# A change to a kernel

A Trainium2 kernel in raw Bass. Each change is traced through the code before it is run; then its result is given, and at the end why.

## The inputs

From the reference program:

~~~python
D_MODEL = 1024
BATCH = 1
SEQ = 256
DEPTH = 2
CONV_DIM = D_MODEL // 2
CONV_WIDTH = 31
POOL_WINDOWS = (2, 4, 8, 16)
N_POOL_GROUPS = len(POOL_WINDOWS)
POOL_DIM = D_MODEL // 2
POOL_GROUP_DIM = POOL_DIM // N_POOL_GROUPS
POOL_GROUP_OUT = D_MODEL // N_POOL_GROUPS
IN_SPLITS = (CONV_DIM, 2 * CONV_DIM, 2 * CONV_DIM + POOL_DIM, 2 * CONV_DIM + POOL_DIM + D_MODEL)
IN_COLS = 2 * CONV_DIM + POOL_DIM + 2 * D_MODEL
D_FF = 2816
N_EXPERTS = 8
TOP_K = 2
D_FF_EXPERT = 3584
RMS_EPS = 1e-6
LN_EPS = 1e-5
kernel_name = "hybrid_conv_pool_gated_moe_trunk"
_drawn_inputs = setup_inputs
def setup_inputs(seed: int = 0) -> dict:
    key = jax.random.key(seed)
    ks = iter(jax.random.split(key, 32))
    n_dense = (DEPTH + 1) // 2
    n_moe = DEPTH // 2
    f32 = jnp.float32
    def nrm(shape, scale):
        return jax.random.normal(next(ks), shape, f32) * scale
    def gain(shape):
        return 1.0 + 0.02 * jax.random.normal(next(ks), shape, f32)
    return {
        "x": nrm((BATCH, SEQ, D_MODEL), 1.0),
        "mix_norm": gain((DEPTH, D_MODEL)),
        "w_in": nrm((DEPTH, D_MODEL, IN_COLS), D_MODEL ** -0.5),
        "conv_dw": nrm((DEPTH, CONV_WIDTH, CONV_DIM), CONV_WIDTH ** -0.5),
        "conv_dw_b": nrm((DEPTH, CONV_DIM), 0.02),
        "conv_ln_g": gain((DEPTH, CONV_DIM)),
        "conv_ln_b": nrm((DEPTH, CONV_DIM), 0.02),
        "w_conv_out": nrm((DEPTH, CONV_DIM, D_MODEL), CONV_DIM ** -0.5),
        "w_pool": nrm((DEPTH, N_POOL_GROUPS, POOL_GROUP_DIM, POOL_GROUP_OUT), POOL_GROUP_DIM ** -0.5),
        "pool_scale": gain((DEPTH, D_MODEL)),
        "w_out": nrm((DEPTH, D_MODEL, D_MODEL), D_MODEL ** -0.5),
        "ffn_norm": gain((DEPTH, D_MODEL)),
        "dense_w_gate": nrm((n_dense, D_MODEL, D_FF), D_MODEL ** -0.5),
        "dense_w_up": nrm((n_dense, D_MODEL, D_FF), D_MODEL ** -0.5),
        "dense_w_down": nrm((n_dense, D_FF, D_MODEL), D_FF ** -0.5),
        "router_w": nrm((n_moe, D_MODEL, N_EXPERTS), D_MODEL ** -0.5),
        "moe_w_gate": nrm((n_moe, N_EXPERTS, D_MODEL, D_FF_EXPERT), D_MODEL ** -0.5),
        "moe_w_up": nrm((n_moe, N_EXPERTS, D_MODEL, D_FF_EXPERT), D_MODEL ** -0.5),
        "moe_w_down": nrm((n_moe, N_EXPERTS, D_FF_EXPERT, D_MODEL), D_FF_EXPERT ** -0.5),
        "final_norm": gain((D_MODEL,)),
    }
def setup_inputs(seed=0):
    import zlib
    import numpy as np
    out = dict(_drawn_inputs(seed))
    spreads = {}
    factors = {}
    for name, (base, spread) in spreads.items():
        noise = np.random.default_rng([zlib.crc32(name.encode()), seed]).standard_normal(out[name].shape)
        drawn = base * np.exp(spread * noise) if base else spread * noise
        out[name] = __import__('jax').numpy.asarray(drawn.astype(out[name].dtype))
    for name, factor in factors.items():
        out[name] = (out[name] * factor).astype(out[name].dtype)
    return out
~~~

## The kernel

This version passes the check below. Parts that the changes do not touch are left out, as marked.

~~~python
from contextlib import ExitStack
import numpy as np
import concourse.bass as bass
from concourse import mybir
ALU = mybir.AluOpType
ACT = mybir.ActivationFunctionType
AX_X = mybir.AxisListType.X
F32 = mybir.dt.float32
F32R = mybir.dt.float32r
I32 = mybir.dt.int32
P = 128
UNIT = 2048
RAW = 7
RMS_EPS, LN_EPS = 1e-6, 1e-5
SPLIT = 3
# ... lines 16 to 21 left out
    def at(self, sem, n):
        per = self.per_item.get(sem.name, 0)
        return n if self.item is None or not per else self.item * per + n
    def next(self, sem, step=1):
        self.n[sem.name] = self.n.get(sem.name, 0) + step
        return self.at(sem, self.n[sem.name])
def trunk_kernel(nc, x, mix_norm, w_in, conv_dw, conv_dw_b, conv_ln_g, conv_ln_b, w_conv_out, w_pool, pool_scale,
                 w_out, ffn_norm, dense_w_gate, dense_w_up, dense_w_down, router_w, moe_w_gate, moe_w_up,
                 moe_w_down, final_norm, out):
    _, S, D = x.shape
    L = w_in.shape[0]
    TAPS, CD = conv_dw.shape[1:]
    GROUPS, GD, GO = w_pool.shape[1:]
    FD = dense_w_gate.shape[2]
    E, _, FE = moe_w_gate.shape[1:]
    TB = S // P
    KD = D // P
    CC = CD // P
    N = 512
    PAD = TAPS - 1
# ... lines 42 to 49 stand in the diff
            first_of[c] = n
            continue
        fresh_one = first_of[c] if c not in last_add else None
        ADDS.append((c, fresh_one, n, last_add.get(c)))
# ... lines 54 to 60 stand in the diff
    k_rows = lambda w: w.rearrange("(k p) n -> p k n", p=P)
    def slab_units(w, c):
        return [(4, N, lambda j=j: k_rows(w)[:, 4 * j:4 * j + 4, c:c + N]) for j in range(2)]
    def row_units(w, r0, blocks):
# ... lines 65 to 77 stand in the diff
        units += [column_unit(w_conv_out[l], 0, c) for c in (0, N)]
        return units + [column_unit(w_out[l], k, c) for k in (0, 4) for c in (0, N)]
    def dense_units():
        g, u, d = dense_w_gate[0], dense_w_up[0], dense_w_down[0]
        units = []
        for c in range(DC):
            units += slab_units(g, c * N) + slab_units(u, c * N)
            if c:
                units += row_units(d, (c - 1) * 4, 4)
# ... lines 87 to 93 stand in the diff
    UI = FC * 6
# ... lines 95 to 98 left out
        units = []
# ... lines 100 to 112 left out
    seldom = [place for turn, place in enumerate(ring_order) if turn not in (0, 4)]
# ... lines 114 to 123 stand in the diff
        last_in[slot] = n
    for slot in range(PLACES):
# ... lines 126 to 130 left out
    with ExitStack() as ctx:
        def sb(name, shape, dt=F32):
            return ctx.enter_context(nc.sbuf_tensor(name, shape, dt))
        def sem(name):
            return ctx.enter_context(nc.semaphore(name))
        vecs = sb("vecs", [P, 56])
# ... lines 137 to 140 left out
        w_hi = sb("w_hi", [P, SPLIT, UNIT], F32R)
        w_lo = sb("w_lo", [P, SPLIT, UNIT], F32R)
        xs = sb("xs", [P, TB, D])
# ... lines 144 to 146 left out
        tokA = sb("tokA", [P, TB, N])
        tokP = sb("tokP", [P, TB, N])
        tap_prod = sb("tap_prod", [P, PRODS, S])
        conv = work[:, 0, :].rearrange("p (c t) -> p c t", c=CC)
# ... lines 151 to 160 left out
        ident = sb("ident", [P, P])
# ... lines 162 to 177 left out
        before = carve(P)
# ... lines 179 to 184 left out
        earlier = carve(E, E)
# ... lines 186 to 195 left out
        vec_rows = work[:, 0, 0:P]
        tap_rows = work[:, 0, P:3 * P].rearrange("p (l c) -> p l c", l=L)
# ... lines 198 to 202 left out
        act_hi = cT_hi[:, :].rearrange("p (b f t) -> p b f t", b=TB, f=4)
        act_lo = cT_lo[:, :].rearrange("p (b f t) -> p b f t", b=TB, f=4)
# ... lines 205 to 207 left out
        tokT_lo = dT_lo[:, :].rearrange("p (k t) -> p k t", k=KD)
# ... lines 209 to 214 stand in the diff
        vecs_landed, taps_landed, rw_landed = sem("vecs_landed"), sem("taps_landed"), sem("rw_landed")
        gain_landed, consts_ready, pool_step = sem("gain_landed"), sem("consts_ready"), sem("pool_step")
        vecT_done, vecs_ready = sem("vecT_done"), sem("vecs_ready")
        tapsT_done, taps_ready = sem("tapsT_done"), sem("taps_ready")
        result_ready, out_stored = sem("result_ready"), sem("out_stored")
        sumsq_ready, meansq_ready, rstd_ready = sem("sumsq_ready"), sem("meansq_ready"), sem("rstd_ready")
        xn_ready, xT_done, hT_hi_ready, hT_ready = sem("xn_ready"), sem("xT_done"), sem("hT_hi_ready"), sem("hT_ready")
        x_ready, dve_step = sem("x_ready"), sem("dve_step")
        left_done = sem("left_done")
        sig_ready, u_ready, p_ready = sem("sig_ready"), sem("u_ready"), sem("p_ready")
        gates_ready, gate_p_scaled = sem("gates_ready"), sem("gate_p_scaled")
        uT_done, uT_ready, conv_step = sem("uT_done"), sem("uT_ready"), sem("conv_step")
        prod_ready, prod_added = sem("prod_ready"), sem("prod_added")
# ... lines 228 to 233 left out
        actT_landed, actT_hi, actT_ready = sem("actT_landed"), sem("actT_hi"), sem("actT_ready")
# ... lines 235 to 261 left out
        MIX0 = MixerBanks((6, 7), (4, 2), (0, 1), (5, 3))
        DENSE = DenseBanks(*MIX0.following())
        MIX1 = MixerBanks(*DENSE.following())
        R_LOW, R_HIGH, R_X0, R_X1 = MIX1.following()
        R_X = R_X0 + R_X1
        assert R_LOW == (0, 1) and R_HIGH == (4, 5) and set(R_X) == {2, 3, 6, 7}
        mT_hi = lambda k: (dT_hi, cT_hi)[k // 4][:, (k % 4) * S:(k % 4 + 1) * S]
        mT_lo = lambda k: (dT_lo, cT_lo)[k // 4][:, (k % 4) * S:(k % 4 + 1) * S]
        V_MIX, V_FFN, V_CB, V_LG, V_LB = 0, 16, 32, 40, 48
        block = ctx.enter_context(nc.Block())
        @block.sync
# ... lines 273 to 282 stand in the diff
                    sp.wait_ge(unit_used, U0 - 2)
                dst = place[slot][:, 0:blocks * width].rearrange("p (k n) -> p k n", k=blocks)
                if isinstance(source, tuple):
# ... lines 286 to 306 stand in the diff
            with sp.Fori(1, E) as i:
# ... lines 308 to 413 left out
        def _(act):
            seen = Seen(PER_ITEM)
            unit = [0]
            def split_to(n):
                while unit[0] < n:
                    u = unit[0]
                    slot, landed, _ = where(u, seen.item is not None)
                    act.wait_ge(raw_landed[slot], seen.at(raw_landed[slot], landed))
                    if u >= SPLIT:
                        act.wait_ge(unit_used, seen.at(unit_used, u - SPLIT + 1))
                    width = unit_width(u)
                    act.activation(w_hi[:, u % SPLIT, 0:width], place[slot][:, 0:width], ACT.Copy).then_inc(hi_ready, 1)
                    unit[0] += 1
            def rstd(b):
                return small[:, 6 + b:7 + b]
# ... lines 429 to 441 stand in the diff
                while prods[0] < len(PRODUCTS) * l + n:
                    c, j = PRODUCTS[prods[0] - len(PRODUCTS) * l]
                    if prods[0] >= PRODS:
                        old_l, old = divmod(prods[0] - PRODS, len(PRODUCTS))
                        act.wait_ge(prod_added, len(ADDS) * old_l + PRODUCT_USED[old])
                    tap = taps[:, l, CC * j + c:CC * j + c + 1]
                    bias = vecs[:, V_CB + CC * l + c:V_CB + CC * l + c + 1] if j == 0 else 0.0
                    act.activation(tap_prod[:, prods[0] % PRODS, :], uT[:, c, j:j + S], ACT.Identity, scale=tap,
                                   bias=bias).then_inc(prod_ready, 1)
                    prods[0] += 1
            def gate_half(done, s, banks):
                dst, c = (gate_c, gate_p)[s // 2], (s % 2) * N
# ... lines 454 to 483 stand in the diff
                    act.activation(uT[:, 2 * i:2 * i + 2, PAD:], bank[M.u[i]][:, :].rearrange("p (c t) -> p c t", c=2),
                                   ACT.Copy).then_inc(uT_ready, 1)
# ... lines 486 to 491 left out
                if l == 0:
# ... lines 493 to 526 stand in the diff
                    act.activation(sq[:, 2 * i * S:2 * (i + 1) * S], work[:, 0, 2 * i * S:2 * (i + 1) * S],
# ... lines 528 to 554 left out
            def hidden_hi(n, dst):
                for b in range(TB):
# ... lines 557 to 569 stand in the diff
                split_to(g + 4)
# ... lines 571 to 577 left out
            for k in (0, 1, 4, 5):
                if k % 2 == 0:
                    act.wait_ge(xT_done, seen.next(xT_done, 1 if k == 0 else 2))
# ... lines 581 to 587 stand in the diff
            act.activation(logT[:, :], bank[0][0:E, 0:S], ACT.Copy).then_inc(logT_ready, 1)
# ... lines 589 to 647 left out
        def _(dve):
# ... lines 649 to 654 left out
                dve.wait_ge(dve_step, steps[0])
# ... lines 656 to 662 stand in the diff
                                      w_hi[:, u % SPLIT, 0:width].bitcast(F32), ALU.subtract).then_inc(lo_ready, 1)
                    unit[0] += 1
            def rstd(b):
                return small[:, 6 + b:7 + b]
# ... lines 667 to 679 stand in the diff
            def conv_step_of(ins, sum_):
                ins.then_inc(conv_step, 1)
# ... lines 682 to 706 stand in the diff
                    part = xs[:, b, h * N:(h + 1) * N]
                    dve.tensor_tensor(part, bank[banks[h][b]][:, :], part, ALU.add).then_inc(x_ready, 1)
            def all_of(unit):
                return lambda: dve.wait_ge(unit_used, seen.at(unit_used, unit))
            def normed_input(U, gain, banks, x_left, x_right):
                x_left()
                split_to(U + 2)
                operand(0, hT_of, hT_rest, gain, banks)
                x_right()
                split_to(U + 3)
# ... lines 717 to 758 stand in the diff
                    dve.tensor_tensor(part, part, bank[M.mean][:, 0:S].unsqueeze(1).to_broadcast([P, 2, S]),
                                      ALU.subtract).then_inc(centred, 1)
# ... lines 761 to 771 left out
                def activated_lo(c):
                    part = slice(c * S, (c + 1) * S)
                    dve.tensor_tensor(cT_lo[:, part], conv[:, c, :], cT_hi[:, part].bitcast(F32), ALU.subtract).then_inc(cT_ready, 1)
                for c in range(CC):
# ... lines 776 to 782 stand in the diff
                        part = gate_p[:, b, h * N:(h + 1) * N]
                        dve.tensor_tensor(part, bank[M.yp[b][h]][:, :], part, ALU.mult).then_inc(yp_merged, 1)
                def merge(h):
# ... lines 786 to 790 left out
                    for b in range(TB):
# ... lines 792 to 804 stand in the diff
                split_to(U + 22)
            def hidden_lo(n, hi, lo):
                for b in range(TB):
# ... lines 808 to 815 stand in the diff
# ... lines 816 to 836 left out
            mixer(1, V, MIX1, lambda: add_to_x(0, DENSE.out, left_half), lambda: add_to_x(1, DENSE.out, all_of(V)))
            add_to_x(0, MIX1.out, all_of(U0 - 1))
            def router_operand(k):
                if k % 2 == 0:
                    dve.wait_ge(xT_done, (2 * L + 1) * KD // 2 + k // 2 + 1)
                g = V_FFN + KD + k
                dve.tensor_scalar(hT[:, k, :], bank[R_X[k // 2]][:, (k % 2) * S:(k % 2 + 1) * S], vecs[:, g:g + 1], None,
                                  ALU.mult).then_inc(routerT_dve, 1)
# ... lines 845 to 857 left out
            def best(values, v, sel):
                step(dve.tensor_reduce(pair[:, v, :], values, AX_X, ALU.max))
                for b in range(TB):
                    ins = dve.scalar_tensor_tensor(route[:, CAND, b, :], values[:, b, :], pair[:, v, b:b + 1], rev[:, b, :],
# ... lines 862 to 897 left out
            for k in range(OVER):
                ins = dve.scalar_tensor_tensor(over_sel[:, k, :], over[:, 1, :], float(k), over[:, 0, :], ALU.is_equal, ALU.mult)
# ... lines 900 to 905 left out
            def overflow_sums(values):
                for k in range(OVER):
                    ins = dve.tensor_tensor(over_part[:, k, :, :], values, over_sel[:, k, :].unsqueeze(1).to_broadcast([P, TB, E]), ALU.mult)
# ... lines 909 to 986 left out
        def _(pe):
            seen = Seen(PER_ITEM)
            def product(dst, a_hi, a_lo, b_hi, b_lo, start, stop):
                nc.tensor.matmul(dst, a_hi, b_hi, start=start, stop=False)
                nc.tensor.matmul(dst, a_hi, b_lo, start=False, stop=False)
# ... lines 992 to 1002 stand in the diff
                                           w_hi[:, s, kk * N:(kk + 1) * N], w_lo[:, s, kk * N:(kk + 1) * N],
# ... lines 1004 to 1007 left out
                    if j == 0 and between is not None:
# ... lines 1009 to 1015 stand in the diff
# ... lines 1016 to 1020 left out
                    last.then_inc(unit_used, 1)
# ... lines 1022 to 1028 stand in the diff
                    if fresh is not None and b == 0:
                        pe.wait_ge(fresh, seen.next(fresh))
                    if amid is not None and n == after:
                        amid()
                    w = slice(kk * N, (kk + 1) * N)
                    last = product(bank[dst[b]][:, :], a_hi(k0 + kk, b), a_lo(k0 + kk, b), w_hi[:, s, w], w_lo[:, s, w],
                                   start and kk == 0, stop and kk == 3)
                last.then_inc(unit_used, 1)
            def transpose_half(source, banks, h):
                for k in range(4 * h, 4 * h + 4):
                    for b in range(TB):
                        last = nc.tensor.transpose(bank[banks[k // 2]][:, (k % 2) * S + b * P:(k % 2) * S + (b + 1) * P],
                                                   source[:, b, k * P:(k + 1) * P], ident[:, :])
                    if k % 2:
                        last.then_inc(xT_done, 1)
            def transpose_x(banks, h):
                pe.wait_ge(x_ready, seen.next(x_ready, TB))
                transpose_half(xs, banks, h)
            def transpose_loaded(h):
                pe.wait_ge(x_landed[h], 16)
                transpose_half(xs, MIX0.x, h)
            def transpose_u(i, banks):
                pe.wait_ge(u_ready, seen.next(u_ready, TB))
                for c in (2 * i, 2 * i + 1):
                    for b in range(TB):
                        last = nc.tensor.transpose(bank[banks[i]][:, (c % 2) * S + b * P:(c % 2) * S + (b + 1) * P],
# ... lines 1055 to 1068 left out
                return [bank[i][:, :] for i in pair]
# ... lines 1070 to 1075 stand in the diff
                pe.wait_ge(gates_ready, seen.next(gates_ready, TB))
                slab(U + 8, hT_hi, hT_lo, low)
                pe.wait_ge(gates_ready, seen.next(gates_ready, TB))
# ... lines 1079 to 1088 stand in the diff
                    for c in range(CC):
                        if c % 2 == 0:
                            pe.wait_ge(centred_sq, seen.next(centred_sq))
                        last = nc.tensor.matmul(bank[M.var][:, 0:S], mean_w[:, :], sq[:, c * S:(c + 1) * S], start=c == 0, stop=c == CC - 1)
# ... lines 1093 to 1099 stand in the diff
                    for g in range(GROUPS):
# ... lines 1101 to 1118 left out
            def hidden_transposes(blocks, n, banks):
                for b in range(blocks):
                    pe.wait_ge(act_ready, seen.next(act_ready))
                    for f in range(n):
                        last = nc.tensor.transpose(bank[banks[b]][:, f * P:(f + 1) * P], tokP[:, b, f * P:(f + 1) * P], ident[:, :])
                    last.then_inc(actT_landed, 1)
            hidden = lambda t: (lambda f, b: t[:, b, f, :])
            pe.wait_ge(vecs_landed, 16 * 5)
            pe.wait_ge(consts_ready, 1)
# ... lines 1128 to 1139 stand in the diff
            down = [(DENSE.out[0][b], DENSE.out[1][b]) for b in range(TB)]
            for c in range(DC + 1):
# ... lines 1142 to 1146 left out
                if c < DC:
                    if c:
                        pe.wait_ge(actT_ready, seen.next(actT_ready, TB))
                    slab(g + 2, hT_hi, hT_lo, high)
# ... lines 1151 to 1171 stand in the diff
            for k in range(KD):
# ... lines 1173 to 1274 left out
~~~

## The check

Each version is built for the chip and then run in the instruction-level simulator with its race detector on. The run must end, and the outputs must be finite and agree with the reference within bounds. A version can fail by a data race, a semaphore race, a deadlock, NaN or inf, wrong values, a read of memory that it has not written, or a refusal by the build. The simulator fills memory that was never written with NaN and refuses most reads of bytes that still belong to an earlier tile.

## Change 1, to the kernel above

~~~diff
--- before.py
+++ after.py
@@ -42,8 +42,15 @@
     WINDOWS = (2, 4, 8, 16)
     REACH = max(WINDOWS)
     PRODS = 6
-    DVE_CHUNKS, ACT_CHUNKS = (0, 2), (1, 3)
-    PRODUCTS = [(c, j) for c in ACT_CHUNKS for j in range(TAPS)]
+    SHARED = 15
+    PRODUCTS = [(1, j) for j in range(TAPS)] + [(3, j) for j in range(SHARED)]
+    DVE_TAPS = [(0, j) for j in range(TAPS)]
+    for j in range(TAPS):
+        DVE_TAPS.append((2, j))
+        if j % 2 and SHARED + j // 2 < TAPS:
+            DVE_TAPS.append((3, SHARED + j // 2))
+    DVE_TAPS.append((3, TAPS - 1))
+    assert sorted(PRODUCTS + DVE_TAPS) == [(c, j) for c in range(4) for j in range(TAPS)]
     ADDS, PRODUCT_USED, first_of, last_add = [], [0] * len(PRODUCTS), {}, {}
     for n, (c, j) in enumerate(PRODUCTS):
         if c not in first_of:
@@ -54,7 +61,7 @@
         last_add[c] = PRODUCT_USED[n] = len(ADDS)
         if fresh_one is not None:
             PRODUCT_USED[fresh_one] = len(ADDS)
-    CONV_STEPS = len(DVE_CHUNKS) * (TAPS + 1)
+    CONV_STEPS = len(DVE_TAPS) + 3
     FC = FE // N
     DC = FD // N
     assert (TB, KD, CC, GROUPS, FC, DC, FD - DC * N) == (2, 8, 4, 4, 7, 5, 256) and L == 2
@@ -65,13 +72,13 @@
         return [(2, D, lambda j=j: k_rows(w)[:, r0 + j:r0 + j + 2, :]) for j in range(0, blocks, 2)]
     def column_unit(w, k, c):
         return (4, N, lambda: k_rows(w)[:, k:k + 4, c:c + N])
-    def paired_units(w, c, d):
-        part = lambda j, c: k_rows(w)[:, 4 * j:4 * j + 4, c:c + N // 2]
-        return [(4, N, (lambda j=j: part(j, c), lambda j=j: part(j, d))) for j in range(2)]
+    def paired_units(w, c):
+        both = w[:, 0:2 * CD].rearrange("(k p) (s n) -> p k s n", p=P, s=2)
+        return [(4, N, lambda j=j: both[:, 4 * j:4 * j + 4, :, c:c + N // 2], 2) for j in range(2)]
     GATES = 3 * CD
     def mixer_units(l):
         w = w_in[l]
-        units = paired_units(w, CD, 0) + paired_units(w, CD + N // 2, N // 2)
+        units = paired_units(w, 0) + paired_units(w, N // 2)
         for c in (GATES, GATES + N, GATES + 2 * N, 2 * CD, GATES + 3 * N):
             units += slab_units(w, c)
         units.append((GROUPS, GO, lambda: w_pool[l].rearrange("g c o -> c g o")))
@@ -87,7 +94,7 @@
         half = [(4, N, (lambda j=j: k_rows(g)[:, 4 * j:4 * j + 4, DC * N:FD],
                         lambda j=j: k_rows(u)[:, 4 * j:4 * j + 4, DC * N:FD])) for j in range(2)]
         last = 4 * (DC - 1)
-        return units + half + [column_unit(d, last, 0)] + row_units(d, 4 * DC, 2) + [column_unit(d, last, N)]
+        return units + half + [column_unit(d, last, c) for c in (0, N)] + row_units(d, 4 * DC, 2)
     MIXER = 2 * 7 + 1 + 2 + 4
     STREAM = mixer_units(0) + dense_units() + mixer_units(1)
     U0 = len(STREAM)
@@ -114,10 +121,18 @@
     rest = [j for j in range(UI) if j not in OFTEN]
     assert len(rest) % len(seldom) == 0
     item_place = [ring_order[OFTEN[j]] if j in OFTEN else seldom[rest.index(j) % len(seldom)] for j in range(UI)]
+    FIRST, PIECES = 2, 4
+    def transfers(n):
+        if n < U0 and isinstance(STREAM[n][2], tuple):
+            return len(STREAM[n][2])
+        return STREAM[n][3] if n < U0 and len(STREAM[n]) == 4 else 1
+    def pieces(n):
+        return n + (PIECES - 1) * min(n, FIRST)
     place_of, landed_at, unit_before, so_far, last_in = [], [], [], [0] * PLACES, [None] * PLACES
     for n in range(U0 + 2 * UI):
         slot = n % RAW if n < U0 else item_place[(n - U0) % UI]
-        so_far[slot] += 32 if n < U0 and isinstance(STREAM[n][2], tuple) else 16
+        if n >= FIRST:
+            so_far[slot] += 16 * transfers(n)
         place_of.append(slot)
         landed_at.append(so_far[slot])
         unit_before.append(last_in[slot])
@@ -209,6 +224,7 @@
         place = [raw[:, i, :] for i in range(RAW)]
         place += [mix[:, 0:UNIT], gates[:, 1, :, :].rearrange("p a d -> p (a d)"), work[:, :, :].rearrange("p b d -> p (b d)")]
         bank = [ctx.enter_context(nc.psum_tensor(f"bank{i}", [P, N], F32)) for i in range(8)]
+        piece_landed = [sem(f"piece_landed{i}") for i in range(FIRST * PIECES)]
         raw_landed = [sem(f"raw_landed{i}") for i in range(PLACES)]
         hi_ready, lo_ready, unit_used = sem("hi_ready"), sem("lo_ready"), sem("unit_used")
         x_landed = [sem(f"x_landed{h}") for h in range(2)]
@@ -273,10 +289,10 @@
         def _(sp):
             seen = Seen(PER_ITEM)
             def load(n, unit):
-                blocks, width, source = unit
+                blocks, width, source = unit[:3]
                 slot, _, before = where(n, seen.item is not None)
                 if before is not None:
-                    sp.wait_ge(lo_ready, seen.at(lo_ready, before + 1))
+                    sp.wait_ge(lo_ready, seen.at(lo_ready, pieces(before + 1)))
                 elif slot == RAW + 2:
                     sp.wait_ge(logitsT_done, 1)
                 elif slot >= RAW:
@@ -286,21 +302,23 @@
                     half = width // 2
                     sp.dma_start(dst[:, :, 0:half], source[0]()).then_inc(raw_landed[slot], 16)
                     sp.dma_start(dst[:, :, half:], source[1]()).then_inc(raw_landed[slot], 16)
+                elif len(unit) == 4:
+                    dst = dst.rearrange("p k (s n) -> p k s n", s=unit[3])
+                    for i in range(unit[3]):
+                        sp.dma_start(dst[:, :, i, :], source()[:, :, i, :]).then_inc(raw_landed[slot], 16)
                 else:
                     sp.dma_start(dst, source()).then_inc(raw_landed[slot], 16)
+            def load_pieces(n, unit):
+                dst = place[n][:, :].rearrange("p (k s n) -> p k s n", k=PIECES, s=unit[3])
+                for k in range(PIECES):
+                    sp.dma_start(dst[:, k, :, :], unit[2]()[:, k, :, :]).then_inc(piece_landed[PIECES * n + k], 16)
             def load_x(h):
                 half = slice(h * N, (h + 1) * N)
                 sp.dma_start(xs[:, :, half], x[0].rearrange("(b p) d -> p b d", p=P)[:, :, half]).then_inc(x_landed[h], 16)
-            rows = 0
-            for v, per in ((mix_norm, KD), (ffn_norm, KD), (conv_dw_b, CC), (conv_ln_g, CC), (conv_ln_b, CC)):
-                sp.dma_start(vec_rows[rows:rows + L * per, :], v.rearrange("l (k p) -> (l k) p", p=P)).then_inc(vecs_landed, 16)
-                rows += L * per
-            load_x(0)
-            load(0, STREAM[0])
-            for l in range(L):
-                sp.dma_start(tap_rows[0:TAPS * CC, l, :], conv_dw[l].rearrange("j (c p) -> (j c) p", p=P)).then_inc(taps_landed, 16)
-            load_x(1)
-            for n, unit in enumerate(STREAM[1:], 1):
+            for n in range(FIRST):
+                load_x(n)
+                load_pieces(n, STREAM[n])
+            for n, unit in enumerate(STREAM[FIRST:], FIRST):
                 load(n, unit)
             for j, unit in enumerate(item_units(0)):
                 load(U0 + j, unit)
@@ -429,13 +447,15 @@
             def sum_of_squares(b):
                 act.activation(junk, xs[:, b, :], ACT.Square, accum_out=small[:, b:b + 1]).then_inc(sumsq_ready, 1)
                 act.wait_ge(sumsq_ready, seen.next(sumsq_ready))
+            def operand_block(k, dst, gain, banks):
+                if k % 2 == 0:
+                    act.wait_ge(xT_done, seen.next(xT_done))
+                scale = 1.0 if gain is None else vecs[:, gain + k:gain + k + 1]
+                act.activation(dst(k), bank[banks[k // 2]][:, (k % 2) * S:(k % 2 + 1) * S], ACT.Copy,
+                               scale=scale).then_inc(hT_hi_ready, 1)
             def operand(h, dst, gain, banks):
                 for k in range(4 * h, 4 * h + 4):
-                    if k % 2 == 0:
-                        act.wait_ge(xT_done, seen.next(xT_done))
-                    scale = 1.0 if gain is None else vecs[:, gain + k:gain + k + 1]
-                    act.activation(dst(k), bank[banks[k // 2]][:, (k % 2) * S:(k % 2 + 1) * S], ACT.Copy,
-                                   scale=scale).then_inc(hT_hi_ready, 1)
+                    operand_block(k, dst, gain, banks)
             hT_of = lambda k: hT_hi[:, k, :]
             prods = [0]
             def tap_products(l, n):
@@ -454,30 +474,43 @@
                 act.wait_ge(unit_used, seen.at(unit_used, done))
                 for b in range(TB):
                     act.activation(dst[:, b, c:c + N], bank[banks[b]][:, :], ACT.Sigmoid, scale=rstd(b)).then_inc(gates_ready, 1)
-            def normed_input(U, gain, banks, x_whole):
+            def normed_input(U, gain, banks):
                 split_to(U + 2)
                 operand(0, hT_of, gain, banks)
                 split_to(U + 3)
-                x_whole()
+                act.wait_ge(x_ready, seen.next(x_ready, 2 * TB))
                 sum_of_squares(0)
                 operand(1, hT_of, gain, banks)
                 sum_of_squares(1)
                 split_to(U + 4)
-            def x_added():
-                act.wait_ge(x_ready, seen.next(x_ready, 2 * TB))
-            def x_loaded():
-                for h in range(2):
-                    act.wait_ge(x_landed[h], 16)
+            def first_input():
+                act.wait_ge(vecT_done, 1)
+                act.activation(vecs[:, :], bank[MIX0.low[0]][:, 0:56], ACT.Copy).then_inc(vecs_ready, 1)
+                act.wait_ge(vecs_ready, 1)
+                for k in range(KD):
+                    operand_block(k, hT_of, V_MIX, MIX0.x)
+                    part = slice((k % PIECES) * N, (k % PIECES + 1) * N)
+                    act.wait_ge(piece_landed[k], 16)
+                    act.activation(w_hi[:, k // PIECES, part], place[k // PIECES][:, part], ACT.Copy).then_inc(hi_ready, 1)
+                unit[0] = FIRST
+                act.wait_ge(consts_ready, 1)
+                sum_of_squares(0)
+                split_to(3)
+                sum_of_squares(1)
                 for i in range(L):
                     act.wait_ge(tapsT_done, i + 1)
                     act.activation(taps[:, i, :], bank[MIX0.high[i]][:, 0:TAPS * CC], ACT.Copy).then_inc(taps_ready, 1)
+                split_to(4)
                 act.wait_ge(taps_ready, L)
             def mixer(l, U, M):
-                normed_input(U, V_MIX + KD * l, M.x, x_added if l else x_loaded)
+                if l:
+                    normed_input(U, V_MIX + KD * l, M.x)
+                else:
+                    first_input()
                 def sigmoid_of_b(i, banks):
                     act.wait_ge(unit_used, seen.at(unit_used, U + 2 + 2 * i))
                     for b in range(TB):
-                        act.activation(tokA[:, b, i * S:(i + 1) * S], bank[banks[b]][:, 0:S], ACT.Sigmoid,
+                        act.activation(tokA[:, b, i * S:(i + 1) * S], bank[banks[b]][:, S:2 * S], ACT.Sigmoid,
                                        scale=rstd(b)).then_inc(sig_ready, 1)
                 def u_columns(i):
                     act.wait_ge(uT_done, seen.next(uT_done))
@@ -493,34 +526,33 @@
                     act.dma_start(row_gain[:, :], pool_scale[0:1, :].to_broadcast([P, D])).then_inc(gain_landed, 16)
                     act.dma_start(rw[:, :, :], router_w[0].rearrange("(k p) e -> p k e", p=P)).then_inc(rw_landed, 16)
                 split_to(U + 6)
-                tap_products(l, 9)
+                tap_products(l, 8)
                 sigmoid_of_b(1, M.high)
                 split_to(U + 7)
                 u_columns(1)
                 tap_products(l, 11)
                 split_to(U + 8)
-                tap_products(l, 17)
+                tap_products(l, 15)
                 gate_half(U + 6, 0, M.low)
                 split_to(U + 9)
-                tap_products(l, 21)
+                tap_products(l, 20)
                 split_to(U + 10)
-                tap_products(l, 28)
+                tap_products(l, 24)
                 gate_half(U + 8, 1, M.high)
                 split_to(U + 11)
-                tap_products(l, 32)
+                tap_products(l, 29)
                 split_to(U + 12)
-                tap_products(l, 39)
+                tap_products(l, 33)
                 gate_half(U + 10, 2, M.low)
                 split_to(U + 13)
-                tap_products(l, 43)
+                tap_products(l, 38)
                 split_to(U + 14)
-                tap_products(l, 50)
+                tap_products(l, 42)
                 act.wait_ge(unit_used, seen.at(unit_used, U + 12))
                 for b in range(TB):
                     act.activation(tokP[:, b, :], bank[M.high[b]][:, :], ACT.Copy, scale=rstd(b)).then_inc(p_ready, 1)
-                tap_products(l, 56)
+                tap_products(l, 46)
                 split_to(U + 15)
-                tap_products(l, len(PRODUCTS))
                 split_to(U + 16)
                 for i in range(2):
                     act.wait_ge(centred, seen.next(centred))
@@ -557,13 +589,15 @@
                     act.wait_ge(actT_landed, seen.next(actT_landed))
                     act.activation(dst[:, b, 0:n, :], bank[DENSE.high[b]][:, 0:n * P].rearrange("p (f t) -> p f t", f=n),
                                    ACT.Copy).then_inc(actT_hi, 1)
-            act.wait_ge(vecT_done, 1)
-            act.activation(vecs[:, :], bank[MIX0.low[0]][:, 0:56], ACT.Copy).then_inc(vecs_ready, 1)
-            act.wait_ge(vecs_ready, 1)
-            act.wait_ge(consts_ready, 1)
+            rows = 0
+            for v, per in ((mix_norm, KD), (ffn_norm, KD), (conv_dw_b, CC), (conv_ln_g, CC), (conv_ln_b, CC)):
+                act.dma_start(vec_rows[rows:rows + L * per, :], v.rearrange("l (k p) -> (l k) p", p=P)).then_inc(vecs_landed, 16)
+                rows += L * per
+            for l in range(L):
+                act.dma_start(tap_rows[0:TAPS * CC, l, :], conv_dw[l].rearrange("j (c p) -> (j c) p", p=P)).then_inc(taps_landed, 16)
             mixer(0, 0, MIX0)
             U = MIXER
-            normed_input(U, V_FFN, DENSE.x, x_added)
+            normed_input(U, V_FFN, DENSE.x)
             act.wait_ge(rstd_ready, seen.next(rstd_ready))
             for c in range(DC + 1):
                 g = U + max(0, 6 * c - 2)
@@ -581,7 +615,7 @@
                 g = V_FFN + KD + k
                 act.activation(hT[:, k, :], bank[R_X[k // 2]][:, (k % 2) * S:(k % 2 + 1) * S], ACT.Copy,
                                scale=vecs[:, g:g + 1]).then_inc(routerT_act, 1)
-            x_added()
+            act.wait_ge(x_ready, seen.next(x_ready, 2 * TB))
             for b in range(TB):
                 sum_of_squares(b)
             act.wait_ge(logitsT_done, 1)
@@ -656,7 +690,7 @@
             def split_to(n):
                 while unit[0] < n:
                     u = unit[0]
-                    dve.wait_ge(hi_ready, seen.at(hi_ready, u + 1))
+                    dve.wait_ge(hi_ready, seen.at(hi_ready, pieces(u + 1)))
                     width = unit_width(u)
                     slot, _, _ = where(u, seen.item is not None)
                     dve.tensor_tensor(w_lo[:, u % SPLIT, 0:width], place[slot][:, 0:width],
@@ -667,13 +701,15 @@
             def mean_squares():
                 dve.wait_ge(sumsq_ready, seen.next(sumsq_ready, TB))
                 dve.tensor_scalar(small[:, 2:4], small[:, 0:2], 1.0 / D, RMS_EPS, ALU.mult, ALU.add).then_inc(meansq_ready, 1)
+            def operand_block(k, hi, lo, gain, banks):
+                src = bank[banks[k // 2]][:, (k % 2) * S:(k % 2 + 1) * S]
+                scale = 1.0 if gain is None else vecs[:, gain + k:gain + k + 1]
+                dve.scalar_tensor_tensor(lo(k), src, scale, hi(k).bitcast(F32), ALU.mult, ALU.subtract).then_inc(hT_ready, 1)
             def operand(h, hi, lo, gain, banks):
                 for k in range(4 * h, 4 * h + 4):
                     if k % 2 == 0:
                         dve.wait_ge(hT_hi_ready, seen.next(hT_hi_ready, 2))
-                    src = bank[banks[k // 2]][:, (k % 2) * S:(k % 2 + 1) * S]
-                    scale = 1.0 if gain is None else vecs[:, gain + k:gain + k + 1]
-                    dve.scalar_tensor_tensor(lo(k), src, scale, hi(k).bitcast(F32), ALU.mult, ALU.subtract).then_inc(hT_ready, 1)
+                    operand_block(k, hi, lo, gain, banks)
             hT_of, hT_rest = (lambda k: hT_hi[:, k, :]), (lambda k: hT_lo[:, k, :])
             conv_steps = [0]
             last_step = {}
@@ -682,25 +718,30 @@
                 conv_steps[0] += 1
                 last_step[sum_] = conv_steps[0]
             def conv_tap(l, c, j, M):
-                part = j % 2
+                part = j % 2 if c != 3 else 0
                 tap = taps[:, l, CC * j + c:CC * j + c + 1]
                 src = uT[:, c, j:j + S]
-                sum_ = bank[M.acc[c // 2]][:, part * S:(part + 1) * S]
-                if j > 1:
+                sum_ = bank[M.u[1]][:, S:2 * S] if c == 3 else bank[M.acc[c // 2]][:, part * S:(part + 1) * S]
+                first = j == SHARED if c == 3 else j < 2
+                if not first:
                     dve.wait_ge(conv_step, last_step[c, part])
                 if j == 0:
                     bias = vecs[:, V_CB + CC * l + c:V_CB + CC * l + c + 1]
                     ins = dve.tensor_scalar(sum_, src, tap, bias, ALU.mult, ALU.add)
-                elif j == 1:
+                elif first:
                     ins = dve.tensor_scalar(sum_, src, tap, None, ALU.mult)
                 else:
-                    dst = sum_ if j < TAPS - 1 else conv[:, c, :]
+                    dst = conv[:, c, :] if j == TAPS - 1 and c != 3 else sum_
                     ins = dve.scalar_tensor_tensor(dst, src, tap, sum_, ALU.mult, ALU.add)
                 conv_step_of(ins, (c, part))
-                if j == TAPS - 1:
-                    odd = bank[M.acc[c // 2]][:, S:2 * S]
-                    dve.wait_ge(conv_step, last_step[c, 0])
-                    conv_step_of(dve.tensor_tensor(conv[:, c, :], odd, conv[:, c, :], ALU.add), (c, 0))
+            def join_sums(l, c, M):
+                dve.wait_ge(conv_step, last_step[c, 0])
+                if c == 3:
+                    dve.wait_ge(prod_added, len(ADDS) * l + last_add[c])
+                    rest = bank[M.u[1]][:, S:2 * S]
+                else:
+                    rest = bank[M.acc[c // 2]][:, S:2 * S]
+                conv_step_of(dve.tensor_tensor(conv[:, c, :], rest, conv[:, c, :], ALU.add), (c, 0))
             def add_to_x(h, banks, finished):
                 finished()
                 for b in range(TB):
@@ -717,42 +758,61 @@
                 operand(1, hT_of, hT_rest, gain, banks)
                 mean_squares()
                 split_to(U + 4)
-            def mixer(l, U, M, x_left, x_right):
-                normed_input(U, V_MIX + KD * l, M.x, x_left, x_right)
+            def first_input():
+                dve.wait_ge(vecs_ready, 1)
+                for k in range(KD):
+                    dve.wait_ge(hT_hi_ready, seen.next(hT_hi_ready))
+                    operand_block(k, hT_of, hT_rest, V_MIX, MIX0.x)
+                    part = slice((k % PIECES) * N, (k % PIECES + 1) * N)
+                    dve.wait_ge(hi_ready, k + 1)
+                    dve.tensor_tensor(w_lo[:, k // PIECES, part], place[k // PIECES][:, part],
+                                      w_hi[:, k // PIECES, part].bitcast(F32), ALU.subtract).then_inc(lo_ready, 1)
+                unit[0] = FIRST
+                split_to(3)
+                mean_squares()
+                split_to(4)
+            def mixer(l, U, M, x_left=None, x_right=None):
+                if l:
+                    normed_input(U, V_MIX + KD * l, M.x, x_left, x_right)
+                else:
+                    first_input()
                 dve.wait_ge(rstd_ready, seen.next(rstd_ready))
                 def u_rows(i, banks):
                     dve.wait_ge(unit_used, seen.at(unit_used, U + 2 + 2 * i))
                     for b in range(TB):
                         dve.wait_ge(sig_ready, seen.next(sig_ready))
                         part = tokA[:, b, i * S:(i + 1) * S]
-                        dve.scalar_tensor_tensor(part, bank[banks[b]][:, S:2 * S], rstd(b), part, ALU.mult, ALU.mult).then_inc(u_ready, 1)
-                tap_list = [(c, j) for c in DVE_CHUNKS for j in range(TAPS)]
+                        dve.scalar_tensor_tensor(part, bank[banks[b]][:, 0:S], rstd(b), part, ALU.mult, ALU.mult).then_inc(u_ready, 1)
                 done = [0]
                 def conv_taps(n):
                     while done[0] < n:
-                        conv_tap(l, *tap_list[done[0]], M)
+                        c, j = DVE_TAPS[done[0]]
+                        conv_tap(l, c, j, M)
+                        if j == TAPS - 1 and c != 3:
+                            join_sums(l, c, M)
                         done[0] += 1
                 u_rows(0, M.low)
                 split_to(U + 5)
                 dve.wait_ge(uT_ready, seen.next(uT_ready))
                 dve.wait_ge(taps_ready, L)
-                conv_taps(8)
+                conv_taps(10)
                 split_to(U + 6)
-                conv_taps(11)
+                conv_taps(13)
                 u_rows(1, M.high)
                 split_to(U + 7)
-                conv_taps(17)
+                conv_taps(21)
                 split_to(U + 8)
-                conv_taps(24)
+                conv_taps(29)
                 split_to(U + 9)
                 conv_taps(31)
                 dve.wait_ge(uT_ready, seen.next(uT_ready))
+                conv_taps(37)
                 for i in range(4):
                     split_to(U + 10 + i)
-                    conv_taps(38 + 7 * i)
+                    conv_taps(45 + 8 * i)
                 split_to(U + 14)
-                conv_taps(len(tap_list))
-                split_to(U + 15)
+                conv_taps(len(DVE_TAPS))
+                join_sums(l, 3, M)
                 dve.wait_ge(mean_done, seen.next(mean_done))
                 for i in range(2):
                     part = conv[:, 2 * i:2 * i + 2, :]
@@ -776,7 +836,6 @@
                     dve.wait_ge(silu_conv, seen.next(silu_conv))
                     step(dve.tensor_copy(cT_hi[:, c * S:(c + 1) * S], conv[:, c, :]))
                     activated_lo(c)
-                dve.wait_ge(unit_used, seen.at(unit_used, U + 15))
                 def gated_pool(h):
                     dve.wait_ge(gate_p_scaled, seen.next(gate_p_scaled, TB))
                     for b in range(TB):
@@ -792,13 +851,14 @@
                         part = slice(h * N, (h + 1) * N)
                         dve.wait_ge(yc_gated, seen.next(yc_gated))
                         dve.tensor_tensor(gate_c[:, b, part], gate_c[:, b, part], gate_p[:, b, part], ALU.add).then_inc(merged_ready, 1)
+                split_to(U + 17)
+                dve.wait_ge(unit_used, seen.at(unit_used, U + 15))
                 gated_pool(0)
-                split_to(U + 17)
-                gated_pool(1)
                 split_to(U + 18)
                 merge(0)
+                gated_pool(1)
+                operand(0, mT_hi, mT_lo, None, M.merged)
                 split_to(U + 19)
-                operand(0, mT_hi, mT_lo, None, M.merged)
                 merge(1)
                 split_to(U + 20)
                 operand(1, mT_hi, mT_lo, None, M.merged)
@@ -808,8 +868,7 @@
                     dve.wait_ge(actT_hi, seen.next(actT_hi))
                     dve.tensor_tensor(lo[:, b, 0:n, :], bank[DENSE.high[b]][:, 0:n * P].rearrange("p (f t) -> p f t", f=n),
                                       hi[:, b, 0:n, :].bitcast(F32), ALU.subtract).then_inc(actT_ready, 1)
-            dve.wait_ge(vecs_ready, 1)
-            mixer(0, 0, MIX0, lambda: None, lambda: None)
+            mixer(0, 0, MIX0)
             U = MIXER
             normed_input(U, V_FFN, DENSE.x, lambda: add_to_x(0, MIX0.out, all_of(U - 1)),
                          lambda: add_to_x(1, MIX0.out, all_of(U)))
@@ -992,11 +1051,14 @@
                 return nc.tensor.matmul(dst, a_lo, b_hi, start=False, stop=stop)
             def slab(U, a_hi, a_lo, banks, fresh=None, amid=None, between=None):
                 for j in range(2):
-                    pe.wait_ge(lo_ready, seen.at(lo_ready, U + j + 1))
+                    if U:
+                        pe.wait_ge(lo_ready, seen.at(lo_ready, pieces(U + j + 1)))
                     s = (U + j) % SPLIT
                     for b, dst in enumerate(banks):
                         for kk in range(4):
                             k = 4 * j + kk
+                            if U == 0 and b == 0:
+                                pe.wait_ge(lo_ready, k + 1)
                             if fresh is not None and b == 0:
                                 pe.wait_ge(fresh, seen.next(fresh))
                             last = product(dst, a_hi[:, k, b * P:(b + 1) * P], a_lo[:, k, b * P:(b + 1) * P],
@@ -1009,7 +1071,7 @@
                         between()
             def rows(U, units, a_hi, a_lo, dst, start, stop, between=None):
                 for j in range(units):
-                    pe.wait_ge(lo_ready, seen.at(lo_ready, U + j + 1))
+                    pe.wait_ge(lo_ready, seen.at(lo_ready, pieces(U + j + 1)))
                     s = (U + j) % SPLIT
                     for b in range(len(dst)):
                         for kk in range(2):
@@ -1022,7 +1084,7 @@
                     if j == 0 and between is not None:
                         between()
             def column_rows(U, k0, a_hi, a_lo, dst, start, stop, fresh=None, amid=None, after=6):
-                pe.wait_ge(lo_ready, seen.at(lo_ready, U + 1))
+                pe.wait_ge(lo_ready, seen.at(lo_ready, pieces(U + 1)))
                 s = U % SPLIT
                 steps = [(b, kk) for b in range(TB) for kk in range(4)]
                 for n, (b, kk) in enumerate(steps):
@@ -1070,6 +1132,7 @@
             def mixer(l, U, M, x_right, next_left):
                 low, high = whole(M.low), whole(M.high)
                 slab(U, hT_hi, hT_lo, low, fresh=hT_ready, amid=x_right)
+                pe.wait_ge(taps_ready, L)
                 slab(U + 2, hT_hi, hT_lo, high, amid=lambda: transpose_u(0, M.u))
                 slab(U + 4, hT_hi, hT_lo, low, amid=lambda: transpose_u(1, M.u))
                 slab(U + 6, hT_hi, hT_lo, high)
@@ -1079,10 +1142,10 @@
                 slab(U + 10, hT_hi, hT_lo, high)
                 def statistics():
                     for c in range(CC):
-                        if c in ACT_CHUNKS:
+                        if c == 1:
                             pe.wait_ge(prod_added, len(ADDS) * l + last_add[c])
                         else:
-                            pe.wait_ge(conv_step, CONV_STEPS * l + (TAPS + 1) * (c // 2 + 1))
+                            pe.wait_ge(conv_step, CONV_STEPS * l + {0: TAPS + 1, 2: CONV_STEPS - 1, 3: CONV_STEPS}[c])
                         last = nc.tensor.matmul(bank[M.mean][:, 0:S], mean_w[:, :], conv[:, c, :], start=c == 0, stop=c == CC - 1)
                     last.then_inc(mean_done, 1)
                     pool_windows(M.pooled)
@@ -1093,7 +1156,7 @@
                     last.then_inc(var_done, 1)
                 pe.wait_ge(gates_ready, seen.next(gates_ready, TB))
                 slab(U + 12, hT_hi, hT_lo, low, between=statistics)
-                pe.wait_ge(lo_ready, seen.at(lo_ready, U + 15))
+                pe.wait_ge(lo_ready, seen.at(lo_ready, pieces(U + 15)))
                 pe.wait_ge(dT_ready, seen.next(dT_ready, 2))
                 s = (U + 14) % SPLIT
                 for b in reversed(range(TB)):
@@ -1128,12 +1191,11 @@
             nc.tensor.transpose(bank[MIX0.low[0]][:, 0:56], vec_rows[0:56, :], ident[0:56, 0:56]).then_inc(vecT_done, 1)
             pe.wait_ge(vecs_ready, 1)
             transpose_loaded(0)
-            pe.wait_ge(taps_landed, 16 * L)
-            for i in range(L):
-                nc.tensor.transpose(bank[MIX0.high[i]][:, 0:124], tap_rows[0:124, i, :], ident[0:124, 0:124]).then_inc(tapsT_done, 1)
             def first_right():
                 transpose_loaded(1)
-                pe.wait_ge(taps_ready, L)
+                pe.wait_ge(taps_landed, 16 * L)
+                for i in range(L):
+                    nc.tensor.transpose(bank[MIX0.high[i]][:, 0:124], tap_rows[0:124, i, :], ident[0:124, 0:124]).then_inc(tapsT_done, 1)
             mixer(0, 0, MIX0, first_right, lambda: transpose_x(DENSE.x, 0))
             U = MIXER
             low, high = whole(DENSE.low), whole(DENSE.high)
@@ -1151,21 +1213,24 @@
                     if c:
                         rows(g + 4, 2, hidden(act_hi), hidden(act_lo), down, c == 1, False)
             pe.wait_ge(actT_ready, seen.next(actT_ready, TB))
-            column_rows(U + 30, 0, hidden(act_hi), hidden(act_lo), DENSE.out[0], False, False,
-                        amid=lambda: hidden_transposes(TB, 2, DENSE.high), after=4)
-            pe.wait_ge(actT_ready, seen.next(actT_ready, TB))
-            pe.wait_ge(lo_ready, seen.at(lo_ready, U + 32))
-            for h in range(2):
+            column_rows(U + 30, 0, hidden(act_hi), hidden(act_lo), DENSE.out[0], False, False)
+            hidden_transposes(TB, 2, DENSE.high)
+            def last_rows(h):
+                s = (U + 32) % SPLIT
                 for b in range(TB):
                     for kk in range(2):
-                        s, w = (U + 31) % SPLIT, slice(kk * D + h * N, kk * D + (h + 1) * N)
+                        w = slice(kk * D + h * N, kk * D + (h + 1) * N)
                         last = product(bank[DENSE.out[h][b]][:, :], late_hi[:, b, kk, :], late_lo[:, b, kk, :],
-                                       w_hi[:, s, w], w_lo[:, s, w], False, (h, kk) == (0, 1))
-                if h == 0:
-                    last.then_inc(left_done, 1)
-            last.then_inc(unit_used, 1)
-            column_rows(U + 32, 0, hidden(act_hi), hidden(act_lo), DENSE.out[1], False, True,
-                        amid=lambda: transpose_x(MIX1.x, 0))
+                                       w_hi[:, s, w], w_lo[:, s, w], False, kk == 1)
+                    if h == 1 and b == 0:
+                        transpose_x(MIX1.x, 0)
+                return last
+            def last_left_rows():
+                pe.wait_ge(actT_ready, seen.next(actT_ready, TB))
+                pe.wait_ge(lo_ready, seen.at(lo_ready, pieces(U + 33)))
+                last_rows(0).then_inc(left_done, 1)
+            column_rows(U + 31, 0, hidden(act_hi), hidden(act_lo), DENSE.out[1], False, False, amid=last_left_rows, after=4)
+            last_rows(1).then_inc(unit_used, 1)
             mixer(1, MIXER + 33, MIX1, lambda: transpose_x(MIX1.x, 1), lambda: transpose_x(R_X, 0))
             low = whole(R_LOW)
             pe.wait_ge(rw_landed, 16)
~~~

### Trace

1. Hunks in diff order.
   - Conv split: `SHARED = 15`, `DVE_TAPS`, `CONV_STEPS`; touches `conv_step`, `prod_added`.
   - `paired_units`: one four-field unit, halves swapped.
   - `dense_units`: final column and row units reordered.
   - `FIRST`, `PIECES`, `transfers`, `pieces`: counts of `raw_landed`, `hi_ready`, `lo_ready`.
   - Eight `piece_landed` semaphores; `load`, `load_pieces`; vector and tap loads move to the ACT queue.
   - ACT: `operand_block`, `first_input`, sigmoid columns, product schedule.
   - DVE: `operand_block`, chunk 3 sum in `bank[M.u[1]]`, `join_sums`, `first_input`, tail order.
   - PE: per-piece waits, `taps_ready`, statistics thresholds, tap transposes, dense tail.

2. Tap counts. `PRODUCTS` is 31 + 15 = 46. `DVE_TAPS` is 31 of chunk 0, 31 of chunk 2, and chunk 3 taps 15..29 placed after odd j = 1..29, then (3,30): 78. Three joins give 81 = `CONV_STEPS`. The join of chunk 0 is step 32, matching `TAPS + 1`. The order ends (2,30) = 78, join(2) = 79, (3,30) = 80, join(3) = 81. PE waits 80 for chunk 2 and 81 for chunk 3, and neither is early. `ADDS` holds 30 + 14 = 44 entries, so `last_add[1]` is 30 and `last_add[3]` is 44. `divmod(prods[0] - PRODS, 46)` stays consistent across layers.

3. Chunk 3's partial sum. Its first DVE write is (3,15), list index 33, after `conv_taps(31)` and the second `uT_ready` wait. That wait covers ACT's read of `bank[M.u[1]]`. `first = j == SHARED` makes that write a plain product, so nothing unwritten is read. Later taps wait `last_step[3, 0]`. `join_sums(l, 3, M)` waits for all 44 pool adds before touching `conv[:, 3, :]`. Its operands are one PSUM and one SBUF tensor, within the one-PSUM-input limit. Does PE write this bank meanwhile? The chunk 0 mean matmul may start after step 32 while chunk 3 is still summed; whether `M.mean` shares the bank is in lines left out. No finding rests on that.

4. Joins for chunks 0 and 2. Tap 30 writes `conv[:, c, :]` under key (c,0); the join waits for it. Tap 29's odd sum has a smaller step number on the same in-order engine, so it is covered too.

5. Weight columns. `both` has s = 0 for columns 0..511 and s = 1 for 512..1023. With c = 0 and 256 every unit block is 256 value columns then 256 gate columns. Sigmoid now reads `S:2 * S` and `u_rows` reads `0:S`. The swap is matched in both readers.

6. Landing counts. Units 0 and 1 use eight semaphores of their own, one DMA each, full count 16. Destination piece k is columns 512k..512k+511, exactly what ACT splits with `k % PIECES`. Slot 0's `raw_landed` starts at unit 7. A later four-field unit issues two DMAs, and `transfers` returns 2, hence 32, awaited whole. Paired tuple units also give 2.

7. Split counts. ACT and DVE increment eight times for units 0 and 1, then once each. `pieces(3)` = 9, `pieces(4)` = 10: correct for units 2 and 3. Reuse of slot 0 waits `pieces(1)` = 4, slot 1 waits 8. PE in slab 0 waits `lo_ready` k + 1 at b = 0, and b = 1 rereads the same pieces. Slab 2 waits 9. Past FIRST the offset is a constant 6, which survives the per-item form.

8. Startup cycle? PE waits `vecs_ready`, transposes the left x, then consumes pieces 0..3 as ACT and DVE produce blocks 0..3. ACT block 4 waits the third `xT_done`, raised from `first_right`, the `amid` callback. The callback's exact place in slab is left out, but it served the same right-half dependency before. ACT waits `tapsT_done` only after block 7, squares and unit 2; those transposes precede the pieces of the second unit. Unit 3 needs `unit_used` 1, raised after unit 0. No cycle appears.

9. Is xs whole before `sum_of_squares(0)`? ACT no longer waits `x_landed`, but it has taken the fourth `xT_done`, and PE waited both halves before those transposes. Covered. The Square follows `consts_ready`. Its `junk` buffer is defined in left-out lines, so an overlap with `tap_rows` cannot be decided.

10. Tap landing. Rows land in `work[:, 0, P:3P]`; PE waits 32. Outputs go to `MIX0.high`, ACT copies them, and PE takes `taps_ready` before slab 2 writes high. DVE also waits `taps_ready` before conv sums overwrite the alias; ACT's products follow the same event.

11. Shared PSUM reads. Previously DVE waited for two `hT_hi_ready` increments, so ACT had left bank `k // 2`. Now DVE block 0 starts after ACT block 0, while ACT may issue block 1 in the same bank. No semaphore orders DVE's block 0 against ACT's block 1. Neither writes, so no data depends on their order. The Trainium skill's PSUM page says two engines reading one bank and quadrant in the same cycle also collide. Do they overlap? ACT first waits for a piece and copies 512 columns, about 186 + 427 = 613 ns; DVE's 256-column read costs about (120 + 256)/0.96 = 392 ns. DVE's following piece subtraction waits on that ACT copy, keeping the engines in step. At these figures the read finishes before ACT block 1, so overlap is possible but not shown.

12. Dense tail. Unit U + 30 completes its left column contribution. U + 31 starts the right one, and after four products the callback waits `actT_ready` and unit 32, then finishes left rows. Units 30, 31, 32 occupy distinct slots modulo 3. Splitting unit 32 needs unit 29 used, already true. `left_done` follows the last left product. `last_rows(1)` raises the final `unit_used` after both right banks finish. ACT's next splits need U + 31 and U + 32, both raised before `transpose_x(MIX1.x, 0)`, so its wait can be met.

13. Mixer tail. DVE splits unit U + 14 later, then waits for its use: order is right. PE statistics require only units up to U + 12. `merge(0)` uses the left half from `gated_pool(0)`. It now precedes the right pool read; whether merged banks reuse `M.yp[b][1]`, and the form of merge's wait, are in left-out lines. DVE's `operand(0)` needs merged transposes, whose preceding conv units U + 15 and U + 16 are already split.

14. Weighing. The changed counts close, and no certain fault is met in the printed lines. The ranked risks are the unordered same-bank reads of step 11, then the bank aliases of steps 3 and 13. The riskiest new memory access is chunk 3's sum in `M.u[1]`, closed against the old reader by the second `uT_ready` wait. The forecast is a pass, with a PSUM conflict as the main alternative.

Verdict before the run: it passes the check (chance of passing: 66 in 100).

### Result

The version failed with a data race.

~~~text
PsumBankConflict: PSUM bank conflict (core 0): DVE READ(bank0) and the earlier Activation READ(bank0) both use PSUM bank 0, partitions 0-31, and nothing orders them: the earlier instruction is Activation instruction #11 and engine DVE is only synchronized with Activation instructions through #9.
Prior Instruction I-1343 : ACT Activation out=[dt.float32r@hT_hi_set+256:[[2048, 128], [1, 256]]] in=[dt.float32@bank0_set+256:[[512, 128], [1, 256]], 0, dt.float32@vecs_set+1:[[56, 128], [1, 1]], 0] func=ActivationFunctionType.Copy  update:S[hT_hi_ready]++1
Current Instruction I-2888 : DVE TensorScalarPtr wait:S[hT_hi_ready]>=1 out=[dt.float32r@hT_lo_set:[[2048, 128], [1, 256]]] in=[dt.float32@bank0_set:[[512, 128], [1, 256]], dt.float32@vecs_set:[[56, 128], [1, 1]], dt.float32@hT_hi_set:[[2048, 128], [1, 256]]] op0=AluOpType.mult reverse0=False op1=AluOpType.subtract reverse1=False apply_transpose=False is_tensor_scalar_addr=False is_scalar_tensor_tensor=True is_tensor_tensor_scan=False negate_second_output=False  update:S[hT_ready]++1
~~~

## Trying a fix

Step 11 found this: DVE block 0 waits only `hT_hi_ready` >= 1 (Activation #9), while Activation #11, block 1, reads the same bank 0. The repair is one wait for two increments at even `k`; the other pairs share the slip.

~~~diff
--- before.py
+++ after.py
@@ -762,5 +762,6 @@
                 dve.wait_ge(vecs_ready, 1)
                 for k in range(KD):
-                    dve.wait_ge(hT_hi_ready, seen.next(hT_hi_ready))
+                    if k % 2 == 0:
+                        dve.wait_ge(hT_hi_ready, seen.next(hT_hi_ready, 2))
                     operand_block(k, hT_of, hT_rest, V_MIX, MIX0.x)
                     part = slice((k % PIECES) * N, (k % PIECES + 1) * N)
~~~

DVE now enters each of the four x banks after both ACT reads of it, and the total count stays eight. ACT blocks 0 to 3 need only the left transposes, and no DVE result, so the longer wait closes no cycle. What remains are aliases in left-out lines: `junk` against `tap_rows`, `M.mean` against `M.u[1]`, and the merged banks against the right pool banks. A second fault there could now show. Chance of passing: 77 in 100.

The patched version passed the check.

The run confirms that the one longer wait cures the conflict on all four x banks; the patched version was not run on a chip. It gives up the overlap of DVE's even block with ACT's odd one. A wait of ACT on `hT_ready` before odd blocks would be another place. "need only the left transposes": blocks 1 to 3 also follow `piece_landed` waits. The forecast's aliases were guesses at left-out lines, and no run names them.

## Why change 1 failed

The rule that decides, stated by the message and by the Trainium skill's PSUM page, is that two engines' reads of one bank and quadrant conflict even in disjoint columns. Before the change, `seen.next(hT_hi_ready, 2)` in DVE's `operand` let both ACT reads of a bank finish first.

A chip can be harmed when the reads overlap: the page measures `PSUM_COLLISION` and wrong read data. That depends on timing and was not run.

The trace in hindsight. Step 11 found the exact pair, then dropped it: "overlap is possible but not shown", after "keeping the engines in step". Only DVE waits on ACT there. The printed ACT loop waits for `xT_done` and `piece_landed`, never for DVE in the left half. Durations order nothing, and the page asks for a semaphore guard per bank and quadrant.

Its figures do not carry over to the next pair, where a DVE subtraction comes before the read. Suppose the pieces have landed, and count from the end of ACT's piece 1 copy. DVE subtracts for about 594 ns, then reads block 2 until about 986. ACT starts to read block 3 at about 970 if block 2 costs 357 ns by the errata cycle table, or at about 1106 if it costs 493 ns by the measured formula with a pointer scale. Whether the reads overlap changes with the formula chosen, so the durations settle nothing.

Step 14 therefore weighed an unordered conflict as a mere risk. Its other candidates, the bank aliases of steps 3 and 13, were not reported in the run of the patched version.

Step 12 has one slip, a harmless one: U + 31 continues the right sum, with start False. The `unit_used` values U + 31 and U + 32 that ACT's next splits need are raised before `transpose_x(MIX1.x, 0)`; only the final `unit_used`, for unit U + 32 itself, comes after it, since `last_rows(1)` calls it after b = 0. `transpose_x` needs `x_ready`, which follows `left_done`. U + 31 also continues the right sum, with start False.

To carry over. When a change makes a consumer wait per block instead of per bank, list the producer's next read of the same PSUM bank and find the semaphore that orders it against the consumer's read. Two reads need this as well, and durations do not supply it.
